# A change to a kernel

A Trainium2 kernel in raw Bass. Each change is traced through the code before it is run; then its result is given, and at the end why.

## The inputs

From the reference program:

~~~python
D_MODEL = 1024
BATCH = 1
SEQ = 512
DEPTH = 1
RWKV_WIDTH = 512
HEAD_DIM = 64
N_HEADS = RWKV_WIDTH // HEAD_DIM
CONV_WIDTH = D_MODEL - RWKV_WIDTH
CONV_KERNEL = 31
CONV_PAD = CONV_KERNEL // 2
DECAY_LORA = 64
ICLR_LORA = 64
GATE_LORA = 160
N_DIR = 2
D_FF = 2816
LN_EPS = 1e-5
GN_EPS = 64e-5
NORM_EPS = 1e-12
DEEPNORM_ALPHA = (2.0 * DEPTH) ** 0.25
DEEPNORM_BETA = (8.0 * DEPTH) ** -0.25
SHIFT_COLS = 3 * RWKV_WIDTH + N_DIR * DECAY_LORA + N_DIR * ICLR_LORA + GATE_LORA
IN_COLS = SHIFT_COLS + 2 * CONV_WIDTH
RWKV_SPLITS = (RWKV_WIDTH, 2 * RWKV_WIDTH, 3 * RWKV_WIDTH,
               3 * RWKV_WIDTH + N_DIR * DECAY_LORA,
               3 * RWKV_WIDTH + N_DIR * DECAY_LORA + N_DIR * ICLR_LORA)
kernel_name = "hybrid_rwkv7_conformer_conv_deepnorm_encoder"
~~~

The reference program's inputs, by name, type and shape:

~~~text
x: float32 [1, 512, 1024]
ffn1_w_in: float32 [1, 1024, 5632]
ffn1_w_out: float32 [1, 2816, 1024]
w_in: float32 [1, 1024, 2976]
mu_prev: float32 [1, 1952]
mu_next: float32 [1, 1952]
w0: float32 [1, 2, 512]
w2: float32 [1, 2, 64, 512]
a0: float32 [1, 2, 512]
a2: float32 [1, 2, 64, 512]
g2: float32 [1, 160, 512]
k_k: float32 [1, 512]
k_a: float32 [1, 512]
r_k: float32 [1, 8, 64]
lnx_g: float32 [1, 512]
lnx_b: float32 [1, 512]
conv_dw: float32 [1, 31, 512]
conv_b: float32 [1, 512]
conv_ln_g: float32 [1, 512]
conv_ln_b: float32 [1, 512]
w_out: float32 [1, 1024, 1024]
ffn2_w_in: float32 [1, 1024, 5632]
ffn2_w_out: float32 [1, 2816, 1024]
ln1_g: float32 [1, 1024]
ln1_b: float32 [1, 1024]
ln2_g: float32 [1, 1024]
ln2_b: float32 [1, 1024]
ln3_g: float32 [1, 1024]
ln3_b: float32 [1, 1024]
~~~

## The kernel

This version passes the check below. Parts that the changes do not touch are left out, as marked.

~~~python
from contextlib import ExitStack
import math
import concourse.bass as bass
from concourse import mybir
F32 = mybir.dt.float32
F32R = mybir.dt.float32r
U8 = mybir.dt.uint8
ALU = mybir.AluOpType
ACT = mybir.ActivationFunctionType
P = 128
SEQ = 512
D_MODEL = 1024
D_FF = 2816
# ... lines 14 to 17 left out
KT = D_MODEL // P
FT = D_FF // P
JT = WIDTH // P
CHUNK = 128
NC = SEQ // CHUNK
MID = CHUNK // 2 - 1
LEVELS = 7
ALPHA = 2.0 ** 0.25
LN_EPS = 1e-5
# ... lines 27 to 36 stand in the diff
MIX_OUT = PROJ_IN + len(PROJ)
FFN2_IN = MIX_OUT + KT
FFN2_OUT = FFN2_IN + 2 * FT
N_ITEMS = FFN2_OUT + FT
# ... lines 41 to 52 left out
def encoder_block(nc, x_t, weights, params, lora, gate_tail, ident_c, head_ones_c, tri_c, level_c, out_t):
    spill = nc.dram_tensor("x1_spill", (P, KT * SEQ), F32, kind="Internal").ap()
    with ExitStack() as ctx:
# ... lines 56 to 63 left out
        head_ones = sb("head_ones", P)
# ... lines 65 to 77 left out
        x_hi = at("x_hi", 24576, KT * SEQ, F32R)
        x_lo = at("x_lo", 40960, KT * SEQ, F32R)
# ... lines 80 to 93 left out
        kk_t = at("kk_t", 73728, JT * SEQ)
# ... lines 95 to 99 left out
        wag_t = at("wag_t", 164352, 4 * SEQ)
        lora_s = at("lora_s", 172544, 4 * 512)
        tmp = at("tmp", 180736, 10 * SEQ)
# ... lines 103 to 113 left out
        state = at("state", 164352, 8 * P)
# ... lines 115 to 126 left out
        ps = [ctx.enter_context(nc.psum_tensor(f"bank{i}", [P, 512], F32)) for i in range(8)]
        def ch(t, j, n=1):
            return t[:, j * SEQ:(j + n) * SEQ]
# ... lines 130 to 135 left out
        hi_ready = sem("hi_ready")
        lo_ready = sem("lo_ready")
        weights_used = sem("weights_used")
        pairs_free = sem("pairs_free")
# ... lines 140 to 144 left out
        x_low = sem("x_low")
# ... lines 146 to 157 left out
        diag_set = sem("diag_set")
# ... lines 159 to 162 left out
        proj_free = [sem(f"proj_free{b}") for b in range(PROJ_BANKS)]
# ... lines 164 to 166 left out
        tile_done = sem("tile_done")
# ... lines 168 to 170 left out
        kk_in, kk_sq, kk_ss, kk_norm, kk_ready = (sem(n) for n in ("kk_in", "kk_sq", "kk_ss", "kk_norm", "kk_ready"))
        act_in, lora_mm, lora_act, gate_mm, gate_out = (
            sem(n) for n in ("act_in", "lora_mm", "lora_act", "gate_mm", "gate_out"))
        cum_ready, exp_ready, exp_used, mult_ready, prep_done, fac_in, fac_ready = (
            sem(n) for n in ("cum_ready", "exp_ready", "exp_used", "mult_ready", "prep_done", "fac_in", "fac_ready"))
# ... lines 176 to 188 left out
        stored = sem("stored")
        block = ctx.enter_context(nc.Block())
        turns = [(n, half) for n in range(NC) for half in range(2)]
        schedule = [("product", 0, p) for p in range(8)] + [("operand", 0, d) for d in range(2)]
# ... lines 193 to 201 stand in the diff
                        [("conv_root", 2), ("head_sum", 0), ("head_sum", 1)], [("conv_root", 3)],
                        [("head_var", 0), ("head_var", 1), ("conv_norm",)]]
                for before, stage in zip([[f] for f in fill[:7]] + side, stages):
                    schedule += before + [stage]
            elif i == len(turns):
                schedule += [("w", i - 1), ("conv_swish",), ("u", i - 1), ("conv_high",), ("mix_weights", 0),
                             ("head_root", 0)] + fill[3:7]
# ... lines 209 to 225 left out
        def nothing(*which):
            pass
        def e_buf(i):
            return ch(tmp, (3, 8)[i % 2])
# ... lines 230 to 237 left out
        def _(sp):
# ... lines 239 to 244 left out
            sp.dma_start(head_ones[:, :], head_ones_c).then_inc(consts_loaded, 16)
            sp.dma_start(tri[:, :], tri_c).then_inc(consts_loaded, 16)
            sp.dma_start(level_f[:, :], level_c).then_inc(consts_loaded, 16)
            with sp.Fori(1, N_ITEMS // 2) as t:
                for s in range(2):
                    g = t * 2
                    sp.wait_ge(hi_ready, g + (s - 1))
                    sp.wait_ge(lo_ready, g + (s - 1))
# ... lines 253 to 259 left out
        def _(pool):
# ... lines 261 to 263 left out
            pool.wait_ge(weights_used, 2 + PROJ_IN)
# ... lines 265 to 267 left out
            pool.dma_start(lora_s[:, 0:1536], lora).then_inc(lora_loaded, 16)
# ... lines 269 to 274 left out
        def _(pe):
            pe.sem_inc(weights_used, 2)
            pe.sem_inc(pairs_free, 2)
            for b in range(PROJ_BANKS):
                pe.sem_inc(proj_free[b], 1)
            def three(bank, s, k, high, low, start, stop):
                wh, wl = w_hi[s][:, k * P:(k + 1) * P], w_lo[s][:, k * P:(k + 1) * P]
# ... lines 282 to 287 stand in the diff
                for k in range(KT):
                    pe.wait_ge(x_low, KT * n_x + k + 1)
                    last = three(bank, s, k, ch(x_hi, k), ch(x_lo, k), k == 0, k == KT - 1)
                last.then_inc(weights_used, 1)
            def down_tile(g, s, f, high, low, first, last_one, order=range(KT), banks_read={}):
                pe.wait_ge(hi_ready, g + 1)
                pe.wait_ge(lo_ready, g + 1)
                for d in order:
                    if d in banks_read:
                        pe.wait_ge(*banks_read[d])
                    last = three(ps[d], s, d, high[:, bass.ds(f * SEQ, SEQ)], low[:, bass.ds(f * SEQ, SEQ)],
                                 first, last_one)
                    if last_one and d < KT - 1:
# ... lines 301 to 307 stand in the diff
                            up_tile(i * 4 + (in0 + 2 * s + part), part, ps[2 * s + part], 2 * e)
                pe.wait_ge(h_ready, FT * e + FT - 2)
                down_tile(out0, 0, 0, h_hi, h_lo, True, False, order=(4, 5, 6, 7, 0, 1, 2, 3),
                          banks_read={0: (h_ready, FT * (e + 1) - 1), 2: (h_ready, FT * (e + 1))})
                with pe.Fori(0, FT // 2 - 1) as i:
                    for s in (1, 0):
                        down_tile(i * 2 + (out0 + 2 - s), s, i * 2 + (2 - s), h_hi, h_lo, False, False)
                down_tile(out0 + FT - 1, 1, FT - 1, h_hi, h_lo, False, True)
            def layer_sums(n):
                for k in range(KT):
                    pe.wait_ge(ln_in, KT * n + k + 1)
                    last = pe.matmul(ps[0][:, :], ones[:, :], ch(y_ln, k), start=k == 0, stop=k == KT - 1)
                last.then_inc(ln_sum, 1)
                for k in range(KT):
                    pe.wait_ge(ln_squared, KT * n + k + 1)
                    last = pe.matmul(ps[1][:, :], ones[:, :], ch(sq_ln, k), start=k == 0, stop=k == KT - 1)
                last.then_inc(ln_var, 1)
            swiglu(FFN1_IN, FFN1_OUT, 0)
# ... lines 326 to 336 stand in the diff
                    pe.wait_ge(tile_done, 2)
                    pe.wait_ge(act_in, 1)
                    pe.wait_ge(kk_norm, JT)
                for d in range(2):
                    for what in range(2):
                        rows = slice(64 * d, 64 * d + 64)
                        i = 4 * j + 2 * d + what
                        if j >= 1:
                            pe.wait_ge(lora_act, i - 3)
# ... lines 346 to 377 stand in the diff
                if use:
                    pe.wait_ge(ring_free[b], use)
                return ps[b]
            def product(i, p):
# ... lines 382 to 384 left out
                bank = ring("product", i, p)
# ... lines 386 to 396 left out
            def ax_stage(i, m):
                for d in range(2):
# ... lines 399 to 405 left out
                    for u in range(4):
                        x_now = ident_r[:, :] if m == 0 else tile_of(tt_i if m == 1 else x_i, d, u)
                        last = pe.matmul(px[:, u * P:(u + 1) * P], tile_of(at_r, d, u), x_now, start=True, stop=True)
                    last.then_inc(lx_mm[d], 1)
            def xy_stage(i, m):
                for d in range(2):
# ... lines 412 to 418 left out
                    if m:
                        for u in range(4):
                            last = pe.matmul(px[:, u * P:(u + 1) * P], y_now[u], tile_of(tt_i, d, u),
                                             start=True, stop=True)
                        last.then_inc(xn_mm[d], 1)
                    for u in range(4):
                        last = pe.matmul(py[:, u * P:(u + 1) * P], tile_of(tt_i, d, u), y_now[u],
                                         start=True, stop=True)
                    last.then_inc(yn_mm[d], 1)
            def newton(i):
                n, half = turns[i]
                for d in range(2):
# ... lines 431 to 435 left out
                    for u in range(4):
                        last = pe.matmul(px[:, u * P:(u + 1) * P], prod(half, d, u, "qb"),
                                         tile_of(x_i, d, u).bitcast(F32), start=False, stop=True,
                                         skip_group_check=True)
                    last.then_inc(nw_mm[d], 1)
            def inverse(i):
                for d in range(2):
# ... lines 443 to 445 left out
                    for u in range(4):
                        last = pe.matmul(py[:, u * P:(u + 1) * P], tile_of(e_i, d, u),
                                         tile_of(y_i, d, u).bitcast(F32), start=True, stop=True)
                    last.then_inc(in_mm[d], 1)
            def tokens(i):
# ... lines 451 to 453 left out
                for k, t in enumerate((b_m, k_m)):
                    bank = ring("tokens", i, k=k)
                    for d in range(2):
                        for jj in range(2):
                            t0 = (d * JT + 2 * half + jj) * SEQ + chunk(n, d) * CHUNK
                            last = pe.transpose(bank[:, (2 * d + jj) * P:(2 * d + jj + 1) * P],
                                                t[:, t0:t0 + CHUNK], ident[:, :])
                    last.then_inc(tok_mm, 1)
# ... lines 462 to 476 left out
            def run_w(i):
# ... lines 478 to 485 left out
                for d, jj in pairs:
# ... lines 487 to 489 left out
                    for u in (2 * jj, 2 * jj + 1):
                        last = pe.matmul(ps[6][:, head_at(d, u)], prod(half, d, u, "qk"), v_of(i, d, u),
                                         start=n == 0, stop=True, skip_group_check=True)
                last.then_inc(w_mm, 1)
            def run_u(i):
# ... lines 495 to 498 left out
                for d in range(2):
                    for u in range(4):
                        c0 = unit(half, d, u) * P
                        last = pe.matmul(ps[6][:, head_at(d, u)], inv[:, c0:c0 + P], w_c[:, head_at(d, u)],
                                         start=True, stop=True)
                last.then_inc(u_mm, 1)
            def run_y(i, p):
# ... lines 506 to 514 left out
                for u in (2 * jj, 2 * jj + 1):
# ... lines 516 to 518 left out
                    last = pe.matmul(o, v_of(i, d, u), prod(half, d, u, "rk"), start=False, stop=True,
                                     skip_group_check=True)
                if p == len(pairs) - 1:
                    last.then_inc(y_mm, 1)
            def run_state(i):
# ... lines 524 to 528 left out
                for d, jj in pairs:
                    o, t = ps[7][:, pair_at(d, jj)], pair_at(d, jj)
                    pe.matmul(o, b_tok[:, t], u_c[:, t], start=True, stop=False)
                    last = pe.matmul(o, k_tok[:, t], v_of(i, d, 2 * jj, 2), start=False, stop=True)
                last.then_inc(s_mm, 1)
            def conv_sum():
                bank = ring("conv_sum")
                for j in range(JT):
                    pe.wait_ge(conv_done, j + 1)
                    last = pe.matmul(bank[:, :], ones[:, :], ch(conv_t, j), start=j == 0, stop=j == JT - 1)
                last.then_inc(cn_sum, 1)
            def conv_var():
                bank = ring("conv_var")
                for j in range(JT):
                    pe.wait_ge(cn_sq, j + 1)
                    last = pe.matmul(bank[:, :], ones[:, :], ch(cn_t, j), start=j == 0, stop=j == JT - 1)
                last.then_inc(cn_var, 1)
            def gate(j):
                bank = ring("gate", j)
                pe.matmul(bank[:, :], lora_s[:, 1024 + j * P:1024 + (j + 1) * P], ch(wag_t, 2), start=True, stop=False)
                pe.matmul(bank[:, :], lora_s[0:32, 1536 + j * P:1536 + (j + 1) * P], wag_t[0:32, 3 * SEQ:4 * SEQ],
                          start=False, stop=True).then_inc(gate_mm, 1)
            def head_sum(j):
                bank = ring("head_sum", j)
                pe.wait_ge(y_out, 2 * (len(turns) - 1 + j // 2))
                pe.matmul(bank[:, :], head_ones[:, :], ch(y_t, j), start=True, stop=True).then_inc(gn_sum, 1)
            def head_var(j):
# ... lines 556 to 562 stand in the diff
                     "head_sum": head_sum, "head_var": head_var, "head_root": nothing, "nothing": nothing}
            for what, *which in schedule:
                steps[what](*which)
            pe.wait_ge(inv_ready[0], len(turns))
# ... lines 567 to 580 left out
        def _(act):
            def high(g, s, turn):
                act.wait_ge(raw_landed[s], turn * 16 + 16)
                act.wait_ge(weights_used, g + 1)
                act.activation(w_hi[s][:, :], raw[s][:, :], ACT.Copy).then_inc(hi_ready, 1)
            def swiglu(in0, out0, e, last):
                with act.Fori(0, FT // 2) as i:
                    for s in range(2):
                        g = i * 4 + (in0 + 2 * s)
                        high(g + 2, 0, i * 2 + (in0 // 2 + s + 1))
                        act.wait_ge(weights_used, g + 3)
                        act.wait_ge(pairs_free, i * 2 + (s + 1 + FT * e))
                        act.activation(ch(sig, s), ps[2 * s][:, :], ACT.Sigmoid).then_inc(sig_ready, 1)
# ... lines 594 to 597 left out
            def norm(n):
                for k in range(KT):
                    act.wait_ge(ln_centered, KT * n + k + 1)
                    act.activation(ch(sq_ln, k), ch(y_ln, k), ACT.Square).then_inc(ln_squared, 1)
# ... lines 602 to 604 left out
                for k in range(KT):
# ... lines 606 to 608 left out
                    if n < 2:
                        act.activation(ch(x_hi, k), ch(y_ln, k), ACT.Identity, **gain).then_inc(x_high, 1)
            high(0, 0, 0)
            for k in range(KT):
                act.wait_ge(x_loaded[k // 2], 16)
                act.activation(ch(x_hi, k), ch(x32, k), ACT.Copy).then_inc(x_high, 1)
            high(1, 1, 0)
            act.wait_ge(consts_loaded, 80)
# ... lines 617 to 639 stand in the diff
                        .then_inc(lora_act, 1)
                    act.wait_ge(lora_mm, 4 * j + 2 * d + 2)
                    act.activation(ch(tmp, 5 * d + 1), ps[5 + 2 * d][:, :], ACT.Sigmoid, bias=col("a0", d * JT + j))\
                        .then_inc(lora_act, 1)
# ... lines 644 to 664 stand in the diff
                g = PROJ_IN + q
                high(g + 2, q % 2, (g + 2) // 2) if g + 2 < MIX_OUT else None
                act.wait_ge(weights_used, g + 3)
                bank = ps[q % PROJ_BANKS]
                if what == "conv_gate":
                    act.activation(u_t[:, j * ULEN + PAD:j * ULEN + PAD + SEQ], bank[:, :], ACT.Sigmoid)\
                        .then_inc(proj_free[q % PROJ_BANKS], 1)
                elif what != "conv_value":
                    if what == "k" and j == 0:
                        act.wait_ge(spilled, 16)
                    dst = {"wd": (wag_t, 0), "ad": (wag_t, 1), "gd": (wag_t, 2 + j), "k": (k_t, j), "r": (r_t, j),
# ... lines 676 to 687 stand in the diff
            def xy_stage(i, m):
                for d in range(2):
                    if m:
                        act.wait_ge(xn_mm[d], i * (LEVELS - 1) + m)
# ... lines 692 to 694 left out
            def newton(i):
# ... lines 696 to 721 left out
            def conv_sum():
                for j in range(JT):
                    act.wait_ge(cn_cent, j + 1)
                    act.activation(ch(cn_t, j), ch(conv_t, j), ACT.Square).then_inc(cn_sq, 1)
# ... lines 726 to 732 left out
            def conv_norm():
# ... lines 734 to 737 left out
                for j in range(JT):
                    act.wait_ge(cn_z, j + 1)
                    act.activation(ch(cn_t, j), ch(conv_t, j), ACT.Sigmoid).then_inc(cn_sig, 1)
            def conv_high():
                for j in range(JT):
                    act.wait_ge(conv_out, j + 1)
                    act.activation(ch(x_hi, JT + j), ch(conv_t, j), ACT.Copy).then_inc(mix_high, 1)
# ... lines 745 to 754 left out
            def head_sum(j):
                act.wait_ge(gn_cent, j + 1)
                act.activation(ch(gn_sq_t, j), ch(y_t, j), ACT.Square).then_inc(gn_sq, 1)
            def head_var(j):
                b = ring_use[("head_var", j, 0)][0]
                act.wait_ge(gn_var, j + 1)
                act.activation(ch(gn_std_t, j), ps[b][:, :], ACT.Sqrt, scale=1.0 / HEAD, bias=eps[3][:, :])\
# ... lines 762 to 768 stand in the diff
                     "gate": gate, "head_sum": head_sum, "head_var": head_var, "head_root": nothing,
                     "nothing": nothing}
            for what, *which in schedule:
                steps[what](*which)
            for k in range(KT):
                if k < JT:
                    act.wait_ge(gn_norm, k + 1)
                    act.activation(ch(y_t, k), ch(y_t, k), ACT.Identity, scale=col("lnx_g", k), bias=col("lnx_b", k))\
# ... lines 777 to 779 left out
                if k < JT:
                    act.wait_ge(mix_in, k + 1)
                    act.activation(ch(x_hi, k), ch(y_t, k), ACT.Copy).then_inc(mix_high, 1)
# ... lines 783 to 786 left out
        def _(dve):
            own_steps = [0]
            def step(ins):
                own_steps[0] += 1
                ins.then_inc(vec, 1)
                dve.wait_ge(vec, own_steps[0])
            def low(g, s):
                dve.wait_ge(hi_ready, g + 1)
                dve.tensor_tensor(w_lo[s][:, :], raw[s][:, :], w_hi[s][:, :].bitcast(F32), ALU.subtract)\
                    .then_inc(lo_ready, 1)
            def swiglu(in0, out0, e, last):
                with dve.Fori(0, FT // 2) as i:
                    for s in range(2):
# ... lines 800 to 803 left out
                        dve.tensor_tensor(ch(h_raw, s), ps[2 * s][:, :], ch(sig, s), ALU.mult).then_inc(gated, 1)
                        low(g + 3, 1)
                        dve.wait_ge(weights_used, g + 4)
                        dve.wait_ge(gated, pair + 1)
                        dve.tensor_tensor(ch(h_raw, s), ps[2 * s + 1][:, :], ch(h_raw, s), ALU.mult)\
                            .then_inc(pairs_free, 1)
                        dve.wait_ge(pairs_free, pair + 3)
                        f = bass.ds(i * (2 * SEQ) + s * SEQ, SEQ)
                        dve.tensor_copy(h_hi[:, f], ch(h_raw, s)).then_inc(h_high, 1)
# ... lines 813 to 827 stand in the diff
                        .then_inc(ln_centered, 1)
                dve.wait_ge(ln_std, n + 1)
                dve.reciprocal(rstd[:, :], std[:, :]).then_inc(ln_rstd, 1)
                dve.wait_ge(ln_rstd, n + 1)
                for k in range(KT + 2):
                    if k < KT:
                        dve.tensor_tensor(ch(y_ln, k), ch(y_ln, k), rstd[:, :], ALU.mult).then_inc(ln_norm, 1)
                    if n < 2 and k >= 2:
                        dve.wait_ge(x_high, KT * (n + 1) + k - 1)
                        dve.tensor_tensor(ch(x_lo, k - 2), ch(x32, k - 2), ch(x_hi, k - 2).bitcast(F32), ALU.subtract)\
                            .then_inc(x_low, 1)
# ... lines 839 to 843 left out
            for k in range(KT):
                dve.wait_ge(x_high, k + 1)
                dve.tensor_tensor(ch(x_lo, k), ch(x32, k), ch(x_hi, k).bitcast(F32), ALU.subtract).then_inc(x_low, 1)
# ... lines 847 to 849 left out
            dve.tensor_copy(ident_r[:, :], ident[:, :]).then_inc(diag_set, 1)
            dve.tensor_scalar(two_r[:, :], ident[:, :], 2.0, None, ALU.mult).then_inc(diag_set, 1)
            dve.tensor_scalar(minus_r[:, :], ident[:, :], -1.0, None, ALU.mult).then_inc(diag_set, 1)
            p0, n0 = PAR["mu_prev"], PAR["mu_next"]
            step(dve.tensor_tensor(own[:, 0:16], par[:, p0:p0 + 16], par[:, n0:n0 + 16], ALU.add))
            dve.tensor_scalar(own[:, 0:16], own[:, 0:16], -1.0, 1.0, ALU.mult, ALU.add).then_inc(own_set, 1)
# ... lines 856 to 860 left out
            def tap(j, k):
                window = u_t[:, j * ULEN + k:j * ULEN + k + SEQ]
                weight = par[:, PAR["conv_dw"] + k * JT + j:PAR["conv_dw"] + k * JT + j + 1]
                if k == 0:
                    step(dve.tensor_scalar(ch(conv_t, j), window, weight, col("conv_b", j), ALU.mult, ALU.add))
                elif k < TAPS - 1:
                    step(dve.scalar_tensor_tensor(ch(conv_t, j), window, weight, ch(conv_t, j), ALU.mult, ALU.add))
# ... lines 868 to 881 stand in the diff
                    dve.wait_ge(mult_ready, 2 * j + d + 1)
                    step(dve.tensor_tensor_scan(cum, h_reset[:, :], rate, 0.0, ALU.mult, ALU.add))
                    step(dve.tensor_tensor(p_view, c_view, c_view[:, :, MID:MID + 1].to_broadcast([P, NC, CHUNK]),
                                           ALU.subtract))
                    f0 = (d * JT + j) * (NC - 1)
                    dve.tensor_tensor(fac[:, f0:f0 + NC - 1].rearrange("p (c a) -> p c a", a=1),
                                      p_view[:, 0:NC - 1, CHUNK - 1:CHUNK], c_view[:, 1:NC, MID:MID + 1],
                                      ALU.add).then_inc(fac_in, 1)
# ... lines 890 to 897 stand in the diff
                    i = 6 * j + 3 * d
                    dve.wait_ge(exp_ready, i + 1)
                    dve.tensor_tensor(b_m[:, slot:slot + SEQ], a, e_buf(i), ALU.mult)
                    dve.tensor_tensor(k_m[:, slot:slot + SEQ], kd, e_buf(i), ALU.mult).then_inc(exp_used, 1)
                    dve.wait_ge(exp_ready, i + 2)
                    dve.scalar_tensor_tensor(q_view[:, :, 0, :], ch(kk_t, j).rearrange("p (c t) -> p c t", c=NC), -1.0,
                                             e_buf(i + 1).rearrange("p (c t) -> p c t", c=NC), ALU.mult, ALU.mult)\
                        .then_inc(exp_used, 1)
                    dve.wait_ge(exp_ready, i + 3)
                    dve.tensor_tensor(q_view[:, :, 1, :], ch(r_t, j).rearrange("p (c t) -> p c t", c=NC),
                                      e_buf(i + 2).rearrange("p (c t) -> p c t", c=NC), ALU.mult)\
                        .then_inc(exp_used, 1)
                    dve.wait_ge(exp_used, i + 3)
                    if d:
                        step(dve.tensor_tensor(ch(k_t, j), ch(tmp, 2), kd, ALU.add))
                        dve.scalar_tensor_tensor(ch(k_t, j), ch(k_t, j), col("r_k", j), ch(r_t, j),
# ... lines 914 to 923 stand in the diff
                g = PROJ_IN + q
                low(g + 2, q % 2) if g + 2 < MIX_OUT else None
                bank, free = ps[q % PROJ_BANKS], proj_free[q % PROJ_BANKS]
                if what == "conv_value":
                    dve.wait_ge(weights_used, g + 3)
                    dve.wait_ge(proj_free[(q - 1) % PROJ_BANKS], 2 + q // PROJ_BANKS)
# ... lines 930 to 932 left out
                    dve.sem_inc(tile_done, 1)
                elif what != "conv_gate":
# ... lines 935 to 940 left out
                    step(dve.scalar_tensor_tensor(later, bank[:, 0:SEQ - 1], col("mu_prev", m), later,
                                                  ALU.mult, ALU.add))
                    step(dve.scalar_tensor_tensor(earlier, bank[:, 1:SEQ], col("mu_next", m), earlier,
                                                  ALU.mult, ALU.add))
                    dve.sem_inc(free, 1)
# ... lines 946 to 954 stand in the diff
                n, half = turns[i]
                d, u = divmod(p, 4)
                b = ring_use[("product", i, p, 0)][0]
# ... lines 958 to 965 left out
            def operand(i, d):
# ... lines 967 to 976 left out
            def ax_stage(i, m):
                for d in range(2):
                    dve.wait_ge(lx_mm[d], i * LEVELS + m + 1)
                    l0 = (d * LEVELS + m) * P
                    dve.tensor_tensor(tt_i[:, d * 512:(d + 1) * 512].rearrange("p (u s) -> p u s", u=4),
                                      ps[2 + d][:, :].rearrange("p (u s) -> p u s", u=4),
                                      level[:, l0:l0 + P].rearrange("p (a s) -> p a s", a=1).to_broadcast([P, 4, P]),
                                      ALU.mult).then_inc(t_ready[d], 1)
            def xy_stage(i, m):
                some_taps((3, 3, 3, 2, 0, 1, 2)[m])
            def newton(i):
# ... lines 988 to 990 left out
            def run_y(i, p):
# ... lines 992 to 995 left out
                for d in range(2):
                    dst = y_t[:, 2 * half * SEQ:(2 * half + 2) * SEQ].rearrange("p (j c t) -> p j c t", j=2, c=NC)[
                        :, :, chunk(n, d), :]
                    src = ps[7][:, 2 * d * CHUNK:(2 * d + 2) * CHUNK].rearrange("p (j t) -> p j t", j=2)
                    if n < NC // 2:
                        dve.tensor_copy(dst, src).then_inc(y_out, 1)
                    else:
                        dve.tensor_tensor(dst, src, dst, ALU.add).then_inc(y_out, 1)
            def run_state(i):
# ... lines 1005 to 1014 left out
                for d in range(2):
                    for jj in range(2):
                        f = (d * JT + 2 * half + jj) * (NC - 1) + (n if d == 0 else NC - 2 - n)
                        c0 = (2 * d + jj) * P
                        dve.scalar_tensor_tensor(now[:, c0:c0 + P], s_new[:, c0:c0 + P], fac[:, f:f + 1],
                                                 head_ones[:, :], ALU.mult, ALU.mult).then_inc(s_out, 1)
            def conv_sum():
                b = ring_use[("conv_sum", 0)][0]
                dve.wait_ge(cn_sum, 1)
                for j in range(JT):
                    dve.scalar_tensor_tensor(ch(conv_t, j), ps[b][:, :], -1.0 / WIDTH, ch(conv_t, j),
                                             ALU.mult, ALU.add).then_inc(cn_cent, 1)
                dve.wait_ge(cn_cent, JT)
                dve.sem_inc(ring_free[b], 1)
            def conv_root(p):
                if p == 0:
                    dve.wait_ge(cn_root, 1)
                part = slice(p * P, (p + 1) * P)
                step(dve.reciprocal(ch(cn_std, 1)[:, part], ch(cn_std, 0)[:, part]))
            def conv_norm():
                for j in range(JT):
                    dve.tensor_tensor(ch(conv_t, j), ch(conv_t, j), ch(cn_std, 1), ALU.mult).then_inc(cn_norm, 1)
            def conv_swish():
                for j in range(JT):
                    dve.wait_ge(cn_sig, j + 1)
                    dve.tensor_tensor(ch(conv_t, j), ch(conv_t, j), ch(cn_t, j), ALU.mult).then_inc(conv_out, 1)
# ... lines 1041 to 1047 left out
            def head_sum(j):
                b = ring_use[("head_sum", j, 0)][0]
                dve.wait_ge(gn_sum, j + 1)
                dve.scalar_tensor_tensor(ch(y_t, j), ps[b][:, :], -1.0 / HEAD, ch(y_t, j), ALU.mult, ALU.add)\
                    .then_inc(gn_cent, 1)
                dve.wait_ge(gn_cent, j + 1)
                dve.sem_inc(ring_free[b], 1)
            def head_root(j):
# ... lines 1056 to 1062 stand in the diff
                     "gate": nothing, "head_sum": head_sum, "head_var": nothing, "head_root": head_root,
                     "nothing": nothing}
            for what, *which in schedule:
                steps[what](*which)
            for k in range(KT):
                if k < JT - 1:
                    head_root(k + 1)
                if k < JT:
# ... lines 1071 to 1077 stand in the diff
                        .then_inc(mix_low, 1)
            dve.wait_ge(reloaded, 16)
            norm(1, FFN2_IN, x_back, ALPHA)
            swiglu(FFN2_IN, FFN2_OUT, 1, 1)
            norm(2, N_ITEMS, x32, 2 * ALPHA)
def kernel(**inputs):
# ... lines 1084 to 1121 left out
    lora = np.ascontiguousarray(np.concatenate(
# ... lines 1123 to 1125 left out
    src, dst = np.arange(CHUNK)[:, None], np.arange(CHUNK)[None, :]
# ... lines 1127 to 1149 left out
~~~

## The check

Each version is built for the chip and then run in the instruction-level simulator with its race detector on. The run must end, and the outputs must be finite and agree with the reference within bounds. A version can fail by a data race, a semaphore race, a deadlock, NaN or inf, wrong values, a read of memory that it has not written, or a refusal by the build. The simulator fills memory that was never written with NaN and refuses most reads of bytes that still belong to an earlier tile.

## Change 1, to the kernel above

~~~diff
--- before.py
+++ after.py
@@ -27,10 +27,13 @@
 GN_EPS = 64e-5
 NORM_EPS = 1e-12
 KAPPA = math.exp(-0.5)
-PROJ = [("wd", 0), ("ad", 0), ("gd", 0), ("gd", 1)]
-PROJ += [("k", j) for j in range(JT)] + [("r", j) for j in range(JT)] + [("v", j) for j in range(JT)]
+PROJ = [("wd", 0), ("ad", 0)] + [("k", j) for j in range(JT)] + [("gd", 0), ("gd", 1)]
+PROJ += [("r", j) for j in range(JT)] + [("v", j) for j in range(JT)]
 PROJ += [(w, j) for j in range(JT) for w in ("conv_gate", "conv_value")]
 PROJ_BANKS = 4
+FIRST_K = PROJ.index(("k", 0))
+RATES_AT = (10, 13, 16, 20)
+LAST_PART_AT = (12, 15, 19, 23)
 FFN1_IN = 0
 FFN1_OUT = FFN1_IN + 2 * FT
 PROJ_IN = FFN1_OUT + FT
@@ -193,9 +196,9 @@
         for i in range(len(turns) + 1):
             stages = [(what, i, m) for m in range(LEVELS) for what in ("ax", "xy")] + [("newton", i), ("inverse", i)]
             fill = [("w", i - 1), ("u", i - 1), ("tokens", i - 1)] + [("y", i - 1, p) for p in range(4)] \
-                if i else [("nothing",)] * 7
+                if i else [("values", j) for j in range(JT)] + [("bonus", j) for j in range(JT - 1)]
             ahead = [("product", i + 1, p) for p in range(8)] if i + 1 < len(turns) else [("nothing",)] * 8
-            fill += ahead[:2] + [("state", i - 1) if i else ("nothing",)] + ahead[2:]
+            fill += ahead[:2] + [("state", i - 1) if i else ("bonus", JT - 1)] + ahead[2:]
             if i == len(turns) - 1:
                 side = [[("conv_sum",)], [("gate", 0)], [("conv_var",)], [("gate", 1)],
                         [("gate", 2), ("conv_root", 0)], [("gate", 3), ("conv_root", 1)],
@@ -282,6 +285,15 @@
                 pe.matmul(bank[:, :], wh, high, start=start, stop=False)
                 pe.matmul(bank[:, :], wh, low, start=False, stop=False)
                 return pe.matmul(bank[:, :], wl, high, start=False, stop=stop)
+            def up_pair(g, bank0, bank1, n_x):
+                pe.wait_ge(hi_ready, g + 2)
+                pe.wait_ge(lo_ready, g + 2)
+                for k in range(KT):
+                    pe.wait_ge(x_low, KT * n_x + k + 1)
+                    for s, bank in enumerate((bank0, bank1)):
+                        last = three(bank, s, k, ch(x_hi, k), ch(x_lo, k), k == 0, k == KT - 1)
+                        if k == KT - 1:
+                            last.then_inc(weights_used, 1)
             def up_tile(g, s, bank, n_x):
                 pe.wait_ge(hi_ready, g + 1)
                 pe.wait_ge(lo_ready, g + 1)
@@ -301,7 +313,12 @@
                         last.then_inc(sums_done, 1)
                 last.then_inc(weights_used, 1)
             def swiglu(in0, out0, e):
-                with pe.Fori(0, FT // 2) as i:
+                pe.wait_ge(pairs_free, FT * e + 1)
+                up_pair(in0, ps[0], ps[1], 2 * e)
+                pe.wait_ge(pairs_free, FT * e + 2)
+                for part in range(2):
+                    up_tile(in0 + 2 + part, part, ps[2 + part], 2 * e)
+                with pe.Fori(1, FT // 2) as i:
                     for s in range(2):
                         pe.wait_ge(pairs_free, i * 2 + (s + 1 + FT * e))
                         for part in range(2):
@@ -326,11 +343,9 @@
             pe.wait_ge(ones_set, 1)
             pe.wait_ge(consts_loaded, 80)
             layer_sums(0)
-            def kk_sums():
-                for j in range(JT):
-                    pe.wait_ge(kk_sq, j + 1)
-                    pe.matmul(ps[4 + j][:, :], head_ones[:, :], ch(tmp, j), start=True, stop=True)\
-                        .then_inc(kk_ss, 1)
+            def kk_sums(j):
+                pe.wait_ge(kk_sq, j + 1)
+                pe.matmul(ps[4 + j][:, :], head_ones[:, :], ch(tmp, j), start=True, stop=True).then_inc(kk_ss, 1)
             def lora(j):
                 if j == 0:
                     pe.wait_ge(lora_loaded, 32)
@@ -346,32 +361,36 @@
                         pe.matmul(ps[4 + i % 4][:, :], lora_s[rows, 512 * what + j * P:512 * what + (j + 1) * P],
                                   wag_t[rows, what * SEQ:(what + 1) * SEQ], start=True, stop=True)\
                             .then_inc(lora_mm, 1)
-            between = {9: [kk_sums], 11: [lambda: lora(0)], 13: [lambda: lora(1)], 15: [lambda: lora(2)],
-                       17: [lambda: lora(3)]}
-            for q in range(len(PROJ)):
+            pe.wait_ge(proj_free[0], 1)
+            pe.wait_ge(proj_free[1], 1)
+            up_pair(PROJ_IN, ps[0], ps[1], 1)
+            for q in range(2, len(PROJ)):
                 b = q % PROJ_BANKS
                 pe.wait_ge(proj_free[b], q // PROJ_BANKS + 1)
                 up_tile(PROJ_IN + q, q % 2, ps[b], 1)
-                for more in between.get(q, []):
-                    more()
-            pe.wait_ge(lora_act, 16)
-            pe.wait_ge(tile_done, 16)
-            for j in range(JT):
+                if 0 <= q - FIRST_K - 2 < JT:
+                    kk_sums(q - FIRST_K - 2)
+                if q + 1 in RATES_AT:
+                    lora(RATES_AT.index(q + 1))
+            pe.wait_ge(prep_done, 2 * JT)
+            pe.wait_ge(diag_set, 3)
+            for b in range(PROJ_BANKS):
+                pe.wait_ge(proj_free[b], len(PROJ) // PROJ_BANKS + 1)
+            def values(j):
+                if j == 0:
+                    pe.wait_ge(lora_act, 4 * 4)
+                    pe.wait_ge(tile_done, 16)
                 if j >= 2:
                     pe.wait_ge(vtok_out, j - 1)
                 for c in range(NC):
                     last = pe.transpose(ps[6 + j % 2][:, c * P:(c + 1) * P],
                                         v_t[:, j * SEQ + c * CHUNK:j * SEQ + (c + 1) * CHUNK], ident[:, :])
                 last.then_inc(vtok_mm, 1)
-            for j in range(JT):
+            def bonus(j):
                 pe.wait_ge(vtok_out, j + 3) if j < 2 else pe.wait_ge(bonus_out, j - 1)
                 pe.wait_ge(bonus_in, j + 1)
                 pe.matmul(ps[6 + j % 2][:, :], head_ones[:, :], ch(k_t, j), start=True, stop=True)\
                     .then_inc(bonus_mm, 1)
-            pe.wait_ge(prep_done, 2 * JT)
-            pe.wait_ge(diag_set, 3)
-            for b in range(PROJ_BANKS):
-                pe.wait_ge(proj_free[b], len(PROJ) // PROJ_BANKS + 1)
             head_rows = [slice(0, 64), slice(64, 128)]
             def ring(*step, k=0):
                 b, use = ring_use[(*step, k)]
@@ -556,7 +575,7 @@
                 bank = ring("head_var", j)
                 pe.wait_ge(gn_sq, j + 1)
                 pe.matmul(bank[:, :], head_ones[:, :], ch(gn_sq_t, j), start=True, stop=True).then_inc(gn_var, 1)
-            steps = {"product": product, "operand": nothing, "ax": ax_stage, "xy": xy_stage, "newton": newton,
+            steps = {"values": values, "bonus": bonus, "product": product, "operand": nothing, "ax": ax_stage, "xy": xy_stage, "newton": newton,
                      "inverse": inverse, "tokens": tokens, "w": run_w, "u": run_u, "y": run_y, "state": run_state,
                      "conv_sum": conv_sum, "conv_var": conv_var, "conv_root": nothing, "conv_norm": nothing, "conv_swish": nothing,
                      "conv_high": nothing, "conv_low": nothing, "mix_weights": nothing, "gate": gate,
@@ -617,23 +636,22 @@
             act.wait_ge(eps_set, 4)
             swiglu(FFN1_IN, FFN1_OUT, 0, 0)
             norm(0)
-            def wag_functions():
-                act.wait_ge(tile_done, 4)
+            def decay_tanh():
+                act.wait_ge(tile_done, 1)
                 act.activation(ch(wag_t, 0), ch(wag_t, 0), ACT.Tanh).then_inc(act_in, 1)
-                act.activation(ch(wag_t, 2, 2), ch(wag_t, 2, 2), ACT.Sigmoid).then_inc(act_in, 1)
-            def kk_squares():
-                for j in range(JT):
-                    act.wait_ge(kk_in, j + 1)
-                    act.activation(ch(tmp, j), ch(kk_t, j), ACT.Square).then_inc(kk_sq, 1)
-            def kk_roots():
-                for j in range(JT):
-                    act.wait_ge(kk_ss, j + 1)
-                    act.activation(ch(tmp, j), ps[4 + j][:, :], ACT.Sqrt).then_inc(kk_norm, 1)
+            def kk_square(j):
+                act.wait_ge(kk_in, j + 1)
+                act.activation(ch(tmp, j), ch(kk_t, j), ACT.Square).then_inc(kk_sq, 1)
+            def kk_root(j):
+                act.wait_ge(kk_ss, j + 1)
+                act.activation(ch(tmp, j), ps[4 + j][:, :], ACT.Sqrt).then_inc(kk_norm, 1)
             def rates(j):
                 if j:
                     act.wait_ge(prep_done, 2 * j)
                 else:
-                    act.wait_ge(kk_ready, 1)
+                    act.wait_ge(kk_ready, JT)
+                    act.wait_ge(tile_done, 2 + JT + 2)
+                    act.activation(ch(wag_t, 2, 2), ch(wag_t, 2, 2), ACT.Sigmoid).then_inc(act_in, 1)
                 for d in range(2):
                     act.wait_ge(lora_mm, 4 * j + 2 * d + 1)
                     act.activation(ch(tmp, 5 * d), ps[4 + 2 * d][:, :], ACT.Sigmoid, bias=col("w0", d * JT + j))\
@@ -644,21 +662,22 @@
                     act.wait_ge(lora_act, 4 * j + 2 * d + 2)
                     act.activation(ch(tmp, 5 * d + 2), ch(tmp, 5 * d + 1), ACT.Identity, scale=col("k_a", j),
                                    bias=own[:, 16 + j:17 + j]).then_inc(mult_ready, 1)
-            def decays(j):
+            def decays(j, first, last):
                 act.wait_ge(cum_ready, 2 * j + 2)
-                for d in range(2):
+                for w in range(first, last):
+                    d = w // 3
                     past, before = ch(tmp, 5 * d + 4), ch(tmp, 5 * d)
-                    sources = [(past, 1), (before, -1), (past, -1)] if d == 0 else \
-                              [(before, -1), (past, 1), (before, 1)]
-                    for w, (src, sign) in enumerate(sources):
-                        i = 6 * j + 3 * d + w
-                        if i >= 2:
-                            act.wait_ge(exp_used, i - 1)
-                        act.activation(e_buf(i), src, ACT.Exp, scale=sign * KAPPA).then_inc(exp_ready, 1)
-            between = {4: [wag_functions], 8: [kk_squares], 10: [kk_roots]}
-            for j in range(JT):
-                between[12 + 2 * j] = [lambda j=j: rates(j)]
-                between[13 + 2 * j] = [lambda j=j: decays(j)]
+                    src, sign = ((past, 1), (before, -1), (past, -1),
+                                 (before, -1), (past, 1), (before, 1))[w]
+                    i = 6 * j + w
+                    if i >= 2:
+                        act.wait_ge(exp_used, i - 1)
+                    act.activation(e_buf(i), src, ACT.Exp, scale=sign * KAPPA).then_inc(exp_ready, 1)
+            between = {}
+            for j, q in enumerate(RATES_AT):
+                for at_q, part in ((q, (rates, j)), (q + 1, (decays, j, 0, 2)), (q + 2, (decays, j, 2, 5)),
+                                   (LAST_PART_AT[j], (decays, j, 5, 6))):
+                    between.setdefault(at_q, []).append(part)
             act.wait_ge(own_set, 2)
             parts = 0
             for q, (what, j) in enumerate(PROJ):
@@ -676,12 +695,19 @@
                            "v": (v_t, j)}[what]
                     m = MU[what, j]
                     act.activation(ch(*dst), bank[:, :], ACT.Identity, scale=own[:, m:m + 1]).then_inc(proj_part, 1)
-                for more in between.get(q, []):
-                    more()
+                if q == 1:
+                    decay_tanh()
+                if 0 <= q - FIRST_K - 1 < JT:
+                    kk_square(q - FIRST_K - 1)
+                if 0 <= q - FIRST_K - 3 < JT:
+                    kk_root(q - FIRST_K - 3)
+                for part, *which in between.get(q, []):
+                    part(*which)
             act.wait_ge(fac_in, 2 * JT)
             act.activation(fac[:, :], fac[:, :], ACT.Exp, scale=-KAPPA).then_inc(fac_ready, 1)
-            act.wait_ge(prep_done, 2 * JT)
-            for j in range(JT):
+            def values(j):
+                if j == 0:
+                    act.wait_ge(prep_done, 2 * JT)
                 act.wait_ge(vtok_mm, j + 1)
                 act.activation(v_tok[:, :].rearrange("p (c w) -> p c w", c=NC)[:, :, j * P:(j + 1) * P],
                                ps[6 + j % 2][:, :].rearrange("p (c w) -> p c w", c=NC), ACT.Copy).then_inc(vtok_out, 1)
@@ -762,7 +788,7 @@
                     .then_inc(gn_std, 1)
                 act.wait_ge(gn_std, j + 1)
                 act.sem_inc(ring_free[b], 1)
-            steps = {"product": nothing, "operand": nothing, "ax": nothing, "xy": xy_stage, "newton": newton,
+            steps = {"values": values, "bonus": nothing, "product": nothing, "operand": nothing, "ax": nothing, "xy": xy_stage, "newton": newton,
                      "inverse": inverse, "tokens": tokens, "w": run_w, "u": run_u, "y": nothing, "state": nothing,
                      "conv_sum": conv_sum, "conv_var": conv_var, "conv_root": nothing, "conv_norm": conv_norm,
                      "conv_swish": nothing, "conv_high": conv_high, "conv_low": nothing, "mix_weights": mix_weights,
@@ -813,15 +839,19 @@
                         dve.wait_ge(h_high, pair + 1)
                         dve.tensor_tensor(h_lo[:, f], ch(h_raw, s), h_hi[:, f].bitcast(F32), ALU.subtract)\
                             .then_inc(h_ready, 1)
-                with dve.Fori(0, FT // 2 - last) as i:
+                with dve.Fori(0, FT // 2 - 1) as i:
                     for s in range(2):
                         low(i * 2 + (out0 + 2 + s), s)
+                if not last:
+                    low(out0 + FT, 0)
             def norm(n, items_done, x, residual):
                 for k in range(KT):
                     dve.wait_ge(sums_done, (KT - 1) * n + k + 1) if k < KT - 1 else \
                         dve.wait_ge(weights_used, 2 + items_done)
                     dve.scalar_tensor_tensor(ch(y_ln, k), ch(x, k), residual, ps[k][:, :], ALU.mult, ALU.add)\
                         .then_inc(ln_in, 1)
+                if n < 2:
+                    low(items_done + 1, 1)
                 dve.wait_ge(ln_sum, n + 1)
                 for k in range(KT):
                     dve.scalar_tensor_tensor(ch(y_ln, k), ps[0][:, :], -1.0 / D_MODEL, ch(y_ln, k), ALU.mult, ALU.add)\
@@ -868,14 +898,15 @@
                 else:
                     dve.scalar_tensor_tensor(ch(conv_t, j), window, weight, ch(conv_t, j), ALU.mult, ALU.add)\
                         .then_inc(conv_done, 1)
-            def kk_normalized():
-                dve.wait_ge(kk_norm, JT)
-                step(dve.tensor_scalar(ch(tmp, 0, 4), ch(tmp, 0, 4), NORM_EPS, None, ALU.max))
-                step(dve.reciprocal(ch(tmp, 0, 4), ch(tmp, 0, 4)))
-                dve.tensor_tensor(kk_t[:, :], kk_t[:, :], ch(tmp, 0, 4), ALU.mult).then_inc(kk_ready, 1)
-                dve.wait_ge(kk_ready, 1)
-            def sums(j):
-                for d in range(2):
+            def kk_normalized(j):
+                dve.wait_ge(kk_norm, j + 1)
+                step(dve.tensor_scalar(ch(tmp, j), ch(tmp, j), NORM_EPS, None, ALU.max))
+                step(dve.reciprocal(ch(tmp, j), ch(tmp, j)))
+                dve.tensor_tensor(ch(kk_t, j), ch(kk_t, j), ch(tmp, j), ALU.mult).then_inc(kk_ready, 1)
+            def sums(j, directions):
+                for d in directions:
+                    if j == 0 and d == 0:
+                        dve.wait_ge(kk_ready, JT)
                     rate, a, kd, cum, past = (ch(tmp, 5 * d + i) for i in range(5))
                     c_view = cum.rearrange("p (c t) -> p c t", c=NC)
                     p_view = past.rearrange("p (c t) -> p c t", c=NC)
@@ -890,8 +921,8 @@
                     dve.tensor_tensor(rate, past, rate, ALU.subtract).then_inc(cum_ready, 1)
                     step(dve.tensor_tensor(kd, kd, ch(k_t, j), ALU.mult))
                     step(dve.tensor_tensor(a, a, ch(kk_t, j), ALU.mult))
-            def operands(j):
-                for d in range(2):
+            def operands(j, directions):
+                for d in directions:
                     a, kd = ch(tmp, 5 * d + 1), ch(tmp, 5 * d + 2)
                     slot = (d * JT + j) * SEQ
                     q_view = qr[:, 2 * slot:2 * slot + 2 * SEQ].rearrange("p (c w t) -> p c w t", c=NC, w=2)
@@ -914,10 +945,11 @@
                                                  ALU.mult, ALU.mult).then_inc(bonus_in, 1)
                         dve.wait_ge(bonus_in, j + 1)
                     dve.sem_inc(prep_done, 1)
-            between = {11: [kk_normalized]}
-            for j in range(JT):
-                between[12 + 2 * j] = [lambda j=j: sums(j)]
-                between[13 + 2 * j] = [lambda j=j: operands(j)]
+            between = {FIRST_K + 4 + j: [(kk_normalized, j)] for j in range(JT)}
+            for j, q in enumerate(RATES_AT):
+                for at_q, part in ((q, (sums, j, (0,))), (q + 1, (sums, j, (1,))), (q + 2, (operands, j, (0,))),
+                                   (LAST_PART_AT[j], (operands, j, (1,)))):
+                    between.setdefault(at_q, []).append(part)
             parts = 0
             dve.wait_ge(pads_set, 2 * JT)
             for q, (what, j) in enumerate(PROJ):
@@ -946,9 +978,9 @@
                     dve.sem_inc(tile_done, 1)
                     if what == "k":
                         dve.tensor_scalar(ch(kk_t, j), ch(k_t, j), col("k_k", j), None, ALU.mult).then_inc(kk_in, 1)
-                for more in between.get(q, []):
-                    more()
-            for j in range(JT):
+                for part, *which in between.get(q, []):
+                    part(*which)
+            def bonus(j):
                 dve.wait_ge(bonus_mm, j + 1)
                 dve.tensor_tensor(ch(v_t, j), ps[6 + j % 2][:, :], ch(v_t, j), ALU.mult).then_inc(bonus_out, 1)
             def product(i, p):
@@ -1056,7 +1088,7 @@
                 dve.wait_ge(gn_std, j + 1)
                 step(dve.reciprocal(ch(gn_std_t, j), ch(gn_std_t, j)))
                 dve.tensor_tensor(ch(y_t, j), ch(y_t, j), ch(gn_std_t, j), ALU.mult).then_inc(gn_norm, 1)
-            steps = {"product": product, "operand": operand, "ax": ax_stage, "xy": xy_stage, "newton": newton,
+            steps = {"values": nothing, "bonus": bonus, "product": product, "operand": operand, "ax": ax_stage, "xy": xy_stage, "newton": newton,
                      "inverse": inverse, "tokens": nothing, "w": nothing, "u": nothing, "y": run_y, "state": run_state,
                      "conv_sum": conv_sum, "conv_var": nothing, "conv_root": conv_root, "conv_norm": conv_norm,
                      "conv_swish": conv_swish, "conv_high": nothing, "conv_low": conv_low, "mix_weights": mix_weights,
@@ -1071,7 +1103,7 @@
                     dve.wait_ge(gn_z, k + 1)
                     step(dve.tensor_tensor(ch(y_t, k), ch(y_t, k), ch(v_t, k), ALU.add))
                     dve.tensor_tensor(ch(y_t, k), ch(y_t, k), ch(gate_t, k), ALU.mult).then_inc(mix_in, 1)
-                low(MIX_OUT + 2 + k, k % 2)
+                low(MIX_OUT + 2 + k, k % 2) if k < KT - 1 else None
                 if k < JT:
                     dve.wait_ge(mix_high, JT + k + 1)
                     dve.tensor_tensor(ch(x_lo, k), ch(y_t, k), ch(x_hi, k).bitcast(F32), ALU.subtract)\
~~~

### Trace

1. The diff in order.
 - `PROJ` becomes wd, ad, k0-3, gd0-1, r0-3, v0-3, conv; `FIRST_K`, `RATES_AT`, `LAST_PART_AT` are new.
 - `fill` for i=0 carries `values` and `bonus` (banks 6 and 7).
 - `up_pair` interleaves two weight items; `swiglu` peels its first trip (banks 0-3).
 - PE: `kk_sums(j)`, `lora(j)` placement, `values`/`bonus` as steps, final waits moved up.
 - ACT: `decay_tanh`, `kk_square`, `kk_root`, `rates`, split `decays`, `values` step (tmp, wag_t, v_tok).
 - DVE: `low` for items 67 and 99 moved into `norm`; `kk_normalized`, `sums`, `operands` split; `bonus` step.
 - Three `steps` tables.

2. Constants: FT=22, PROJ_IN=66, 24 projections, MIX_OUT=90, FFN2_IN=98, N_ITEMS=164. FIRST_K=2, so k is q=2-5, gd 6-7, r 8-11, v 12-15, conv 16-23. Conv positions and their bank parity are the old ones. Host packing and `MU` are in left-out lines; whether they follow `PROJ` cannot be read.

3. Does `up_pair` deadlock, since item g+1 must be ready before item g ends? For g=0 ACT does `high(0,0,0)` and `high(1,1,0)` before `swiglu`, whose first `high(2, 0, ...)` waits `weights_used` 3. DVE's loop visibly starts at items 2 and 3, so lows 0 and 1 lie before it. For g=66, DVE does `low(out0 + FT, 0)` = item 66, then `low(items_done + 1, 1)` = 67 in norm(0), before the `x_low` increments that PE also needs. For g=98, the mix loop now stops at `low(98, 0)` (k=6), and norm(1) does item 99. Each low occurs once and in order: 46-65 by ten trips, 66, 67. FFN2 still covers 144-163.

4. Can `low(67,1)` overwrite weights in use? It waits `hi_ready` 68; ACT's high of 67 waits `weights_used` 68, which is item 65 done. The old DVE needed the same high before its norm, so that high does not depend on norm(0). The `ln_in` increments precede it, so PE's sums over `y_ln` are not held either.

5. `up_pair` itself: k runs outside, banks alternate, each bank has start at k=0 and stop at k=7. Item g increments on s=0, item g+1 on s=1; the Trainium skill's tensor-engine page says matmuls complete in program order, so the counts mean what ACT and DVE take them to mean. The peeled second pair waits `pairs_free` FT*e+2 and uses items in0+2, in0+3 on banks 2, 3, as trip i=0 did. Trips 1 to 10 remain. For the projections, banks 0 and 1 held norm sums; the first matmul waits `x_low` 9, which follows both reads through centring, std and rstd.

6. kk chain. DVE q=2 raises `kk_in` 1; ACT squares j=0 after q=3; PE sums it after q=4 into bank 4; ACT takes the root after q=5; DVE normalizes after q=6. For j=3 these are q=5, 6, 7, 8, 9. Each wait points to an earlier tile position. Could ACT at q=5 wait on PE stuck behind ACT? PE after q=4 needs only ACT's q=3 part. The weights of q=5 are made at ACT q=3 and DVE q=3, so it closes.

7. `decay_tanh` after q=1 waits `tile_done` 1, which is wd. `lora(0)`, after PE q=9, waits `tile_done` 2, `act_in` 1 and `kk_norm` 4 (ACT q=8). `rates(0)` at q=10 waits `kk_ready` 4 (DVE q=9), so overwriting tmp 0-2 is after the last kk read, and `tile_done` 8 (gd1 at q=7) before the gate sigmoid. The k write into k_t now comes at q=2, still behind `act.wait_ge(spilled, 16)`. Banks 4-7 were read by the roots before `lora(0)`, closed by `kk_norm` 4.

8. Does an early sigmoid on wag_t get lost for `gate`? It precedes the first `lora_act` increment on ScalarE, a strict FIFO engine by the skill, and PE's `values(0)` waits `lora_act` 16, long before `gate`.

9. Rates and decays. j=0: sums at 10 and 11, ACT exps 0,1 at 11 behind `cum_ready` 2. e_buf is tmp 3 and tmp 8, the two cum buffers; both scans and their readers come before `cum_ready` 2. At q=12 ACT runs w=2,3,4 and 5; DVE runs d=0 then d=1, in the order they are appended to the list under 12. w=4 waits `exp_used` 3, given by operands d=0; w=5 waits 4, given by d=1's first pair.

10. j=2, the split case: q=18 ACT w=2,3,4, i=14,15,16; i=16 waits `exp_used` 15, reached by DVE d=0 at q=18. DVE needs exp_ready 15, given by i=14. At q=19, i=17 waits 16, from d=1's first product; DVE's q=19 is conv_value waiting `proj_free[2]` 6, raised by ACT at q=18 before its decay part. `rates(3)` at q=20 waits `prep_done` 6, reached at DVE q=19. j=3 ends at q=23 alike. Sources and signs in the six-entry tuple equal the old two lists.

11. PE `lora(1..3)` after q=12, 15, 19 wait `lora_act` i-3, whose rates are at 10, 13, 16. No cycle: DVE q=11 needs ACT q=10, which needs `lora(0)` and earlier DVE tiles. r_t(3) is ready at q=11, before operands at 12.

12. Do ring or stage matmuls now hit banks 4-7 before ACT has read the lora results? PE first waits `prep_done` 8. DVE reaches that only past `mult_ready` 8, which ACT raises after `lora_act` 16. That orders it even though the explicit wait now sits in `values(0)`.

13. Schedule for i=0: fill is 7+2+1+6=16 against 16 stages. `values(2)` reuses bank 6 after `vtok_out` 1; `bonus(0)` waits 3, `bonus(1)` waits 4, `bonus(2)` and `bonus(3)` wait `bonus_out` 1 and 2. ACT copies and DVE multiplies at matching positions, so no circular wait.

14. Is bank 6 or 7 rewritten by `run_w(0)` or `run_y(0)` before DVE reads bonus 2 or 3? `bonus(3)` precedes stage 9 (xy m=4). DVE then raises `t_ready` in ax m=5 and 6, which the later inverse stages need before i=1's work. DVE is in order, so the reads precede. v_tok: PE saw `vtok_out` 4 in `bonus(1)`. v_t is multiplied in place only after `bonus_mm`, issued behind all transposes.

15. k_t, v_t and v_tok now share time with products, operands and the first taps. The addresses of k_t, v_t, conv_t, tt_i and the ring table are left out, so an alias cannot be excluded or shown. `kk_t` at 73728 is read only before the schedule. tmp and wag_t are finished by `prep_done` 8 except the gate half.

16. Weighing: no printed line shows a fault. The riskiest new access is `bonus(3)` reading k_t and filling bank 7 inside turn 0; `pe.wait_ge(bonus_out, j - 1)` closes its bank and `bonus_mm` closes its reader. Remaining risk is a hidden alias (a race) or hidden `PROJ` indexing. The forecast is a pass.

Verdict before the run: it passes the check (chance of passing: 82 in 100).

### Result

The version passed the check.

## Why change 1 passed

A near version deadlocked:

~~~text
DeadlockException: Deadlock detected!
simulate(): machine quiescent with 12 timeline(s) still parked — deadlock:
  Core 0: DVE waits for ACT, ACT waits for DVE.
  The program has branches, so an instruction said to be still to come may never run.
  Core 0: DVE is stuck at I-6391 (TensorTensor, kernel.py:817): hi_ready (Sem108) is 80 and must be >= 81. ACT I-5064 (Activation, kernel.py:603) would add 1, but comes 5 instructions after I-5055, where ACT is stuck; 25 more instructions would add to it.
[cut]
~~~

From that version to this one (the hunks that bear on the fault; one other is left out):

~~~diff
--- before.py
+++ after.py
@@ -34,4 +34,5 @@
 FIRST_K = PROJ.index(("k", 0))
 RATES_AT = (10, 13, 16, 20)
+LAST_PART_AT = (12, 15, 19, 23)
 FFN1_IN = 0
 FFN1_OUT = FFN1_IN + 2 * FT
@@ -662,15 +663,20 @@
                     act.activation(ch(tmp, 5 * d + 2), ch(tmp, 5 * d + 1), ACT.Identity, scale=col("k_a", j),
                                    bias=own[:, 16 + j:17 + j]).then_inc(mult_ready, 1)
-            def decays(j):
+            def decays(j, first, last):
                 act.wait_ge(cum_ready, 2 * j + 2)
-                for d in range(2):
+                for w in range(first, last):
+                    d = w // 3
                     past, before = ch(tmp, 5 * d + 4), ch(tmp, 5 * d)
-                    sources = [(past, 1), (before, -1), (past, -1)] if d == 0 else \
-                              [(before, -1), (past, 1), (before, 1)]
-                    for w, (src, sign) in enumerate(sources):
-                        i = 6 * j + 3 * d + w
-                        if i >= 2:
-                            act.wait_ge(exp_used, i - 1)
-                        act.activation(e_buf(i), src, ACT.Exp, scale=sign * KAPPA).then_inc(exp_ready, 1)
+                    src, sign = ((past, 1), (before, -1), (past, -1),
+                                 (before, -1), (past, 1), (before, 1))[w]
+                    i = 6 * j + w
+                    if i >= 2:
+                        act.wait_ge(exp_used, i - 1)
+                    act.activation(e_buf(i), src, ACT.Exp, scale=sign * KAPPA).then_inc(exp_ready, 1)
+            between = {}
+            for j, q in enumerate(RATES_AT):
+                for at_q, part in ((q, (rates, j)), (q + 1, (decays, j, 0, 2)), (q + 2, (decays, j, 2, 5)),
+                                   (LAST_PART_AT[j], (decays, j, 5, 6))):
+                    between.setdefault(at_q, []).append(part)
             act.wait_ge(own_set, 2)
             parts = 0
@@ -696,8 +702,6 @@
                 if 0 <= q - FIRST_K - 3 < JT:
                     kk_root(q - FIRST_K - 3)
-                if q in RATES_AT:
-                    rates(RATES_AT.index(q))
-                if q - 1 in RATES_AT:
-                    decays(RATES_AT.index(q - 1))
+                for part, *which in between.get(q, []):
+                    part(*which)
             act.wait_ge(fac_in, 2 * JT)
             act.activation(fac[:, :], fac[:, :], ACT.Exp, scale=-KAPPA).then_inc(fac_ready, 1)
~~~

The most breakable place is the two-buffer exchange of exponentials. `e_buf` alternates `tmp` chunks 3 and 8, so the third exp (`w`=2, `i`=6j+2) must pass `act.wait_ge(exp_used, i - 1)`, and DVE grants that only in `operands`, at tile q+2 of each rates position. Up to `j`=2, DVE starts that tile with `low(g + 2, q % 2)`, which waits for ACT's `high` of the same tile.

The near version ran all six exps at q+1. For j=0 that is tile 11. ACT had then made items up to 79, so `hi_ready` was 80. DVE at tile 12 needed item 80 (66+12+2), so 81, exactly the message. ACT was stuck at I-5055, likely the exp `i`=2 waiting for `exp_used` 1; the message does not print that wait.

The passing version puts only `(decays, j, 0, 2)` at q+1, and neither exp needs an `operands` call of the same j. `(decays, j, 2, 5)` runs at q+2, after that tile's `high` where it has one, and `(decays, j, 5, 6)` at `LAST_PART_AT[j]`, where DVE runs `operands(j, (1,))`. The kernel before the change had `decays` and `operands` both at `13 + 2 * j`. The deciding rule comes from the code: a wait inside a tile may depend only on work the other engine reaches without this engine's next `high`.

On a chip. No chip run of this version is shown, and a pass in the simulator leaves that open.

The trace in hindsight. The forecast was right. Steps 9 and 10 carried it: they place exps 0 and 1 at tile 11, the next ones at tile 12, and for j=2 follow `exp_used` 15 and 16 and `proj_free[2]` 6; all recount correctly. Neither names the link that broke the near version, DVE's `low` waiting for `hi_ready` before `operands`; step 6 checks such a weight dependence only for the kk chain. Steps 2 and 15 left the host packing, `MU`, the tensor addresses and the ring table open because their lines are left out; the pass settles these for the simulator. Step 14 also leans on the left-out schedule lines.

To carry over. When work is moved between positions of a software pipeline whose engines also exchange weight tiles, check for each wait in a moved part that the engine granting it can reach the grant without the waiting engine's next `high` or `low`.
